# A change to a kernel

A Trainium2 kernel in Tile. Each change is traced through the code before it is run; then its result is given, and at the end why.

## The inputs

From the reference program:

~~~python
D_MODEL = 1024
BATCH = 1
SEQ = 1024
DEPTH = 2
CTX_LEN = 256
GRID_W = 64
N_MIXERS = 3
MIXER_POOL = 0
MIXER_ATTN = 1
MIXER_RET = 2
POOL_WINDOWS = (2, 4, 8, 16)
POOL_GROUP = D_MODEL // 4
ATTN_HEADS = 8
ATTN_KV_HEADS = 2
ATTN_HEAD_DIM = D_MODEL // ATTN_HEADS
ATTN_GROUP = ATTN_HEADS // ATTN_KV_HEADS
Q_BLOCK = 128
ROPE_THETA = 10000.0
RET_HEADS = 4
RET_DK = D_MODEL // RET_HEADS
RET_DV = 2 * D_MODEL // RET_HEADS
RET_CHUNK = 128
D_FF = 2816
CONV_WIDTH = 3
EPS = 1e-6
kernel_name = 'hybrid_pool_gqa_retention_convffn_dit'
_drawn_inputs = setup_inputs
def setup_inputs(seed: int = 0) -> dict:
    key = jax.random.key(seed)
    ks = jax.random.split(key, 22)
    n_pool, n_attn, n_ret = _layer_counts()
    d = D_MODEL
    def nrm(k, shape):
        return jax.random.normal(k, shape, jnp.float32)
    def w(k, shape, fan_in, gain=1.0):
        return nrm(k, shape) * (gain * fan_in ** -0.5)
    def ones_noise(k, shape):
        return 1.0 + 0.05 * nrm(k, shape)
    decay_base = jnp.asarray(np.log(2.0 ** (5 + np.arange(RET_HEADS)) - 1.0).astype(np.float32))
    return {
        'x': nrm(ks[0], (BATCH, SEQ, d)),
        'c': nrm(ks[1], (BATCH, d)),
        'ctx': nrm(ks[2], (BATCH, CTX_LEN, d)),
        'c_ctx': nrm(ks[3], (d,)),
        'ada_w': w(ks[4], (DEPTH, d, 6 * d), d, 0.5),
        'ada_b': 0.01 * nrm(ks[5], (DEPTH, 6 * d)),
        'norm_w': ones_noise(ks[6], (DEPTH, 2, d)),
        'pool_w': w(ks[7], (n_pool, 4, POOL_GROUP, POOL_GROUP), POOL_GROUP),
        'pool_b': 0.01 * nrm(ks[8], (n_pool, d)),
        'pool_scale': ones_noise(ks[9], (n_pool, d)),
        'attn_w_qkv': w(ks[10], (n_attn, d, (ATTN_HEADS + 2 * ATTN_KV_HEADS) * ATTN_HEAD_DIM), d),
        'attn_q_gain': ones_noise(ks[11], (n_attn, ATTN_HEAD_DIM)),
        'attn_k_gain': ones_noise(ks[12], (n_attn, ATTN_HEAD_DIM)),
        'attn_w_o': w(ks[13], (n_attn, ATTN_HEADS * ATTN_HEAD_DIM, d), ATTN_HEADS * ATTN_HEAD_DIM),
        'ret_w_in': w(ks[14], (n_ret, d, 2 * RET_HEADS * RET_DK + 2 * RET_HEADS * RET_DV), d),
        'ret_decay_logit': decay_base[None, None, :] + 0.1 * nrm(ks[15], (n_ret, 2, RET_HEADS)),
        'ret_gn_w': ones_noise(ks[16], (n_ret, RET_HEADS * RET_DV)),
        'ret_w_out': w(ks[17], (n_ret, RET_HEADS * RET_DV, d), RET_HEADS * RET_DV),
        'ffn_w_up': w(ks[18], (DEPTH, d, 2 * D_FF), d),
        'ffn_conv_w': w(ks[19], (DEPTH, CONV_WIDTH, 2 * D_FF), CONV_WIDTH),
        'ffn_conv_b': 0.01 * nrm(ks[20], (DEPTH, 2 * D_FF)),
        'ffn_w_down': w(ks[21], (DEPTH, D_FF, d), D_FF),
    }
def setup_inputs(seed=0):
    import zlib
    import numpy as np
    out = dict(_drawn_inputs(seed))
    spreads = {}
    factors = {'ctx': 8.0,
     'c_ctx': 3.441,
     'ada_b': 3.839,
     'pool_b': 8.0,
     'pool_scale': 3.914,
     'attn_q_gain': 8.0,
     'attn_k_gain': 8.0,
     'ffn_conv_b': 8.0}
    for name, (base, spread) in spreads.items():
        noise = np.random.default_rng([zlib.crc32(name.encode()), seed]).standard_normal(out[name].shape)
        drawn = base * np.exp(spread * noise) if base else spread * noise
        out[name] = __import__('jax').numpy.asarray(drawn.astype(out[name].dtype))
    for name, factor in factors.items():
        out[name] = (out[name] * factor).astype(out[name].dtype)
    return out
~~~

## The kernel

This version passes the check below. Parts that the changes do not touch are left out, as marked.

~~~python
from contextlib import ExitStack
import numpy as np
import concourse.bass as bass
import concourse.tile as tile
from concourse import mybir
from concourse.masks import make_identity
from concourse._compat import with_exitstack
F32 = mybir.dt.float32
F32R = mybir.dt.float32r
AF = mybir.ActivationFunctionType
ALU = mybir.AluOpType
AX = mybir.AxisListType
PSUM = bass.MemoryType.PSUM
DRAM = bass.MemoryType.DRAM
P = 128
D = 1024
KT = D // P
LAT = 1024
CTX = 256
TOK = LAT + CTX
NT = TOK // P
NLT = LAT // P
# ... lines 23 to 31 left out
SEGS = ((0, LAT), (LAT, CTX))
# ... lines 33 to 39 left out
def _rope_table():
    pos = np.arange(LAT)
# ... lines 42 to 47 left out
def _band_table():
# ... lines 49 to 51 left out
    for g, w in enumerate(WINDOWS):
# ... lines 53 to 64 left out
def backbone(ctx: ExitStack, tc: tile.TileContext, io, out: bass.AP):
# ... lines 66 to 70 left out
    x1_d = dram.tile([TOK, D], F32, name="x1_d")
    x2_d = dram.tile([LAT, D], F32, name="x2_d")
    g0_d = [dram.tile([P, TOK], F32, name=f"g0_d{j}") for j in range(NJ)]
    sg0_d = [dram.tile([2, P, LAT], F32, name=f"sg0_d{f}") for f in range(NJ // 2)]
    tw0_d = [dram.tile([2, P, D], F32, name=f"tw0_d{f}") for f in range(NJ // 2)]
    row_d = dram.tile([4, D], F32, name="row_d")
    nc.alloc_sbuf_tensor("arena", [P, HEAP * 256], F32)
    arena0 = nc.sbuf_base - HEAP * 1024
    cp = ctx.enter_context(tc.tile_pool(name="const", bufs=1))
    pp = ctx.enter_context(tc.tile_pool(name="psum", bufs=1, space=PSUM))
    ident = cp.tile([P, P], F32, name="ident")
    ones = cp.tile([P, 2, 32], F32, name="ones")
    c_t = cp.tile([P, KT, 32], F32, name="c_t")
# ... lines 84 to 86 left out
    mod = cp.tile([P, 2, 6, 2, KT], F32, name="mod")
    eps = cp.tile([P, 1], F32, name="eps")
    pick = cp.tile([P, 2, 4], F32R, name="pick")
    part = cp.tile([P, 6], F32, name="part")
# ... lines 91 to 94 left out
    psum = pp.tile([P, 8 * 512], F32, name="psum")
    def at(kb, *shape, r=False):
        n, o = int(np.prod(shape)), int(round(kb * 1024))
        key = o, n, r
        if key not in placed:
            placed[key] = nc.alloc_sbuf_tensor_at(
                f"a{o}_{n}{'r' if r else ''}", [P, n], F32R if r else F32, offset=arena0 + o).ap()
        v = placed[key]
# ... lines 103 to 107 left out
    class Ring:
        def __init__(self, items):
            self.items, self.n = list(items), 0
        def __call__(self):
            self.n += 1
            return self.items[(self.n - 1) % len(self.items)]
    def bank(b):
        return psum[:, b * 512 : (b + 1) * 512]
    tm_lat, tm_ctx = at(TM, NLT, D), at(TM + 4 * NLT, NT - NLT, D)
    def tm(i, *cut):
        v = tm_lat[:, i] if i < NLT else tm_ctx[:, i - NLT]
        return v[:, cut[0] : cut[1]] if cut else v
    def tm_pair(i):
        return tm_lat[:, i : i + 2] if i < NLT else tm_ctx
    make_identity(nc, ident)
    nc.vector.memset(eps, EPS)
# ... lines 124 to 126 left out
    nc.gpsimd.memset(c_t, 0.0)
    def split(hi, lo, src, lo_eng=None):
        nc.scalar.copy(hi, src)
        (lo_eng or nc.gpsimd).tensor_tensor(out=lo, in0=src, in1=hi.bitcast(F32), op=ALU.subtract)
    def mm3(ps, lh, ll, rh, rl, first, last, shared=False):
        nc.tensor.matmul(ps, lh, rh, start=first, stop=False, skip_group_check=shared)
        nc.tensor.matmul(ps, lh, rl, start=False, stop=False, skip_group_check=shared)
        nc.tensor.matmul(ps, ll, rh, start=False, stop=last, skip_group_check=shared)
    def rstd_a(ss, n_mean, r):
        nc.scalar.activation(r, ss, AF.Sqrt, scale=1.0 / n_mean, bias=eps)
    def rstd_b(ss, n_mean, m, r, t):
        nc.vector.tensor_scalar(out=m, in0=ss, scalar1=1.0 / n_mean, scalar2=EPS, op0=ALU.mult, op1=ALU.add)
        nc.vector.reciprocal(r, r)
        nc.vector.scalar_tensor_tensor(out=t, in0=m, scalar=-0.5, in1=r, op0=ALU.mult, op1=ALU.mult)
        nc.vector.tensor_tensor(out=t, in0=t, in1=r, op=ALU.mult)
        nc.vector.scalar_tensor_tensor(out=r, in0=t, scalar=1.5, in1=r, op0=ALU.add, op1=ALU.mult)
    def rstd_from(ss, n_mean, m, r, t):
        rstd_a(ss, n_mean, r)
        rstd_b(ss, n_mean, m, r, t)
    todo = []
    def on(t, *fns):
        for fn in fns:
            todo.append((t, len(todo), fn))
    raw = Ring(at(160 + 4 * q, D) for q in range(4))
    dts = [(at(10 * k, TOK, r=True), at(10 * k + 5, TOK, r=True)) for k in range(KT)]
    pwl = [(at(o, 4, 2, 256, r=True), at(o + 8, 4, 2, 256, r=True)) for o in (80, 120)]
    pwr = at(144, 4, 2, 256)
    bands = [at(112 + 2.125 * v, BAND) for v in range(3)]
    scaled = [at(112 + 2.125 * (3 + i), BAND) for i in range(NT)]
    edges = at(139.75, EDGE)
    rcc, r0 = (at(157 + 0.5 * q, P) for q in range(2))
    gateb, gates, poolb = (at(153 + q, 256) for q in range(3))
    r1, rc = at(152, P), [at(152.5 + 0.5 * q, P) for q in range(4)]
    arow0 = Ring(at(158 + q, 256) for q in range(2))
    mixrow = [at(96 + 4 * s, D) for s in range(2)]
# ... lines 162 to 168 stand in the diff
    nc.vector.tensor_reduce(out=part[:, 0:4], in_=idg[:, 0:4], axis=AX.X, op=ALU.add)
    nc.vector.tensor_tensor(out=part[:, 4:5], in0=part[:, 2:3], in1=part[:, 3:4], op=ALU.add)
    nc.vector.tensor_tensor(out=part[:, 5:6], in0=part[:, 0:1], in1=part[:, 1:2], op=ALU.add)
    nc.vector.tensor_tensor(out=part[:, 5:6], in0=part[:, 5:6], in1=part[:, 4:5], op=ALU.subtract)
    def row_parts(x, hi, y, to):
# ... lines 174 to 183 stand in the diff
        if i == 2:
            nc.sync.dma_start(bands[0], io["band"][:, 0:BAND])
            nc.sync.dma_start(edges, io["band"][:, BAND : BAND + EDGE])
        if i == 0:
            nc.sync.dma_start(rcc[0:8], io["c"].rearrange("b (k p) -> (b k) p", p=P))
            nc.sync.dma_start(rcc[8:16], io["c_ctx"].rearrange("(k p) -> k p", p=P))
    def rows_load():
        nc.sync.dma_start(r0[0:48], ada_b_rows(io, 0))
        nc.sync.dma_start(r0[48:80], io["norm_w"].rearrange("l s (k p) -> (l s k) p", p=P))
    def group_load(n):
        dst, src, c = ((poolb, io["pool_b"], 0), (gateb, io["ada_b"], 2 * D), (gates, io["pool_scale"], 0))[n // 4]
        g = n % 4
        row = src[0:1, c + g * 256 : c + (g + 1) * 256]
        nc.sync.dma_start(dst[32 * g : 32 * g + 32], row.partition_broadcast(32).rearrange("p a b -> p (a b)"))
    def rows_load2():
        nc.sync.dma_start(r1[0:48], ada_b_rows(io, 1))
        for l in range(2):
            nc.sync.dma_start(rc[2 * l][0:88], io["ffn_conv_w"][l, 0:2].rearrange("t (k p) -> (t k) p", p=P))
            nc.sync.dma_start(rc[2 * l + 1][0:44], io["ffn_conv_w"][l, 2].rearrange("(k p) -> k p", p=P))
            nc.sync.dma_start(rc[2 * l + 1][44:88], io["ffn_conv_b"][l].rearrange("(k p) -> k p", p=P))
        nc.sync.dma_start(gain[:, 0], io["attn_q_gain"].partition_broadcast(P).rearrange("p a b -> p (a b)"))
        nc.sync.dma_start(gain[:, 1], io["attn_k_gain"].partition_broadcast(P).rearrange("p a b -> p (a b)"))
# ... lines 206 to 208 left out
    def queue(key, kb, fn):
        loads.append((tenant.get(kb), fn))
        tenant[kb] = key
    def pump(key=None):
        used.add(key)
        while loads and loads[0][0] in used:
            loads.pop(0)[1]()
    def queue_ada(n, kb):
        def fn():
            u, k = units0[n // KT], n % KT
            loaded[n] = at(kb, D)
            nc.sync.dma_start(loaded[n], ada_w[0, k * P : (k + 1) * P, u * D : (u + 1) * D])
        queue(n, kb, fn)
    def pw_in():
        for g in range(4):
            nc.sync.dma_start(pwr[:, g], io["pool_w"][0, g].rearrange("(k p) c -> p k c", p=P))
    adab = [cols[:, 16:64], cols[:, 112:160]]
    normw = cols[:, 64:96].rearrange("p (l s k) -> p l s k", l=2, s=2)
    def rows_in(src, a, b):
        pt, n = one(), b - a
        nc.tensor.transpose(pt[:, 0:n], src[0:n], ident[0:n, 0:n])
        nc.vector.tensor_copy(cols[:, a:b], pt[:, 0:n])
    def silu_c():
        for q in range(4):
            nc.scalar.activation(c_t[:, :, q], cols[:, 8 * (q % 2) : 8 * (q % 2) + 8], AF.Silu)
    def rows_in2():
# ... lines 235 to 238 left out
        nc.scalar.copy(cols[:, 112:160], pt[:, 0:48])
        for l in range(2):
            nc.scalar.copy(conv[l], pt[:, 64 + 176 * l : 240 + 176 * l].rearrange("p (t k) -> p t k", t=4))
    def to_row(src, n, r, ps, stg):
        nc.tensor.transpose(ps[0 : n * KT, 0:P], src, ident)
# ... lines 244 to 247 left out
    def ada_mm(n):
        wt, k, ps = loaded.pop(n), n % KT, bank(7)[:, 0:256]
        for j in range(4):
            nc.tensor.matmul(
                ps[32 * j : 32 * j + 32], c_t[:, k, :], wt[:, j * 256 : (j + 1) * 256],
                start=k == 0, stop=k == KT - 1, tile_position=(0, 32 * j))
        pump(n)
# ... lines 255 to 258 left out
    def ada_row(row=None, on_act=False):
        row = arow0() if row is None else row
        if on_act:
            nc.scalar.copy(row, bank(7)[:, 0:256])
# ... lines 263 to 266 left out
    def ada_turn(u, pt):
        ptv = turned_rows(arows.pop(), pt)
        bias = adab[0][:, u * 8 : u * 8 + 8].rearrange("p (j b) -> p b j", b=2)
        for s in range(2):
            nc.vector.tensor_tensor(
                out=mod[:, 0, u, s].rearrange("p (j b) -> p b j", b=2), in0=ptv[:, :, :, s], in1=bias, op=ALU.add)
    def scale_cols(l, sub, streams):
        for s in range(streams):
            m = mod[:, l, 3 * sub + 1, s]
            nc.vector.scalar_tensor_tensor(
                out=m, in0=m, scalar=1.0, in1=normw[:, l, sub], op0=ALU.add, op1=ALU.mult)
    ss, mm_, rs, tt_ = (st[:, q, 0:NT] for q in range(4))
    def square(i, out_, on_act):
        if on_act:
            nc.scalar.activation(out_, tm(i), AF.Square, accum_out=ss[:, i : i + 1])
        else:
            nc.vector.scalar_tensor_tensor(
                out=out_, in0=tm(i), scalar=1.0, in1=tm(i), op0=ALU.mult, op1=ALU.mult, accum_out=ss[:, i : i + 1])
    def rstd_of(a, b):
        rstd_from(ss[:, a:b], D, mm_[:, a:b], rs[:, a:b], tt_[:, a:b])
    def make_bands():
        o = 0
        for v in (1, 2):
            eng = nc.vector if v == 1 else nc.gpsimd
            eng.tensor_copy(bands[v], bands[0])
            for g, w in enumerate(WINDOWS):
                n = w // 2 if v == 1 else w // 2 - 1
                q = BOFF[g] + (w // 2 - 1 if v == 1 else P)
                if n:
                    eng.tensor_copy(bands[v][:, q : q + n], edges[:, o : o + n])
                o += n
    def scale_band(i):
        v = 1 if i in (0, NLT) else 2 if i in (NLT - 1, NT - 1) else 0
        nc.vector.tensor_scalar(out=scaled[i], in0=bands[v], scalar1=rs[:, i : i + 1], scalar2=1.0,
                                op0=ALU.mult, op1=ALU.mult)
    def window(kt, o, n):
        g = kt // 2
        w = WINDOWS[g]
        so, sn = next((a, m) for a, m in SEGS if a <= o < a + m)
        tiles = list(range(o // P, (o + n) // P))
        tiles += [i for i in (tiles[0] - 1, tiles[-1] + 1) if so <= i * P < so + sn]
        parts = []
        for i in tiles:
            first = i * P - w // 2 + 1
# ... lines 311 to 354 stand in the diff
        for s in range(2):
            sh = mod[:, 0, 0, s]
            for g, w in enumerate(WINDOWS):
                k2 = slice(2 * g, 2 * g + 2)
                nc.vector.tensor_scalar(out=zs[:, k2, s], in0=sh[:, k2], scalar1=float(w), scalar2=1.0 / w,
                                        op0=ALU.mult, op1=ALU.mult)
            nc.vector.tensor_tensor(out=zs[:, :, s], in0=zs[:, :, s], in1=sh, op=ALU.subtract)
        nc.vector.tensor_copy(zs[:, :, 2:4], zs[:, :, 0:2])
    def shift_b(ps):
        for b in range(2):
            for g in range(4):
                nc.tensor.matmul(ps[32 * g : 32 * g + 32, 0:256], zs[:, 2 * g + b], pwr[:, g, b],
                                 start=b == 0, stop=b == 1, tile_position=(0, 32 * g))
        nc.vector.tensor_tensor(out=row_x, in0=ps[:, 0:256], in1=poolb, op=ALU.add)
        row_parts(row_x, row_hi, row_y, bias_t)
    def square2(i):
        square(i, junk2, True)
    def keep(i):
        nc.sync.dma_start(x1_d[i * P : (i + 1) * P], tm(i))
    def norm2(i, on_act=False):
        if on_act:
            nc.scalar.activation(xh2[i], tm(i), AF.Copy, scale=rs[:, i : i + 1])
# ... lines 377 to 386 stand in the diff
            loads.append((None, rows_load))
        if n == 7:
# ... lines 389 to 438 stand in the diff
    hfr = Ring(at(120 + q, CTX) for q in range(4))
    def h2_at(o, k):
        return tuple(h[k // (KT // 2)][:, k % (KT // 2)] if o == 512 else h[:, k] for h in h2[o])
    T3 = 0.648
    def hl(kb, *shape):
        n = int(np.prod(shape)) / 256
        return at(kb, *shape, r=True), at(kb + n, *shape, r=True)
    def play(pe, acts):
        acts = sorted(acts, key=lambda a: a[0])
        t = n = 0
        for dur, fn in pe:
            while n < len(acts) and acts[n][0] <= t + 1e-6:
                acts[n][1]()
                n += 1
            fn()
            t += dur
        for _, fn in acts[n:]:
            fn()
    def span(pe):
        return sum(d for d, _ in pe)
    NH2, HC = NJ // 2, 512
    def tt2(o, x, y, op):
        return lambda: nc.vector.tensor_tensor(out=o, in0=x, in1=y, op=op)
    def sums_load(src, dst):
        nc.sync.dma_start(dst.rearrange("p a b -> p (a b)"), src)
    def kept(dst, wa, wb):
        return [lambda q=q, w=w: nc.sync.dma_start(dst[q], w.rearrange("p a b -> p (a b)")) for q, w in enumerate((wa, wb))]
    def units_sums(dst, wa, wb, swap=False):
        (a11, a21), (a12, a22) = ((w[:, swap], w[:, 1 - swap]) for w in (wa, wb))
        return [tt2(a22, a21, a22, ALU.add), tt2(a21, a11, a21, ALU.subtract), tt2(a11, a22, a11, ALU.subtract),
                tt2(a12, a12, a11, ALU.subtract)], kept(dst, wa, wb)
    def weights_sums(dst, wa, wb):
        b11, b12, b21, b22 = wa[:, 0], wa[:, 1], wb[:, 0], wb[:, 1]
        return [tt2(b11, b12, b11, ALU.subtract), tt2(b12, b22, b12, ALU.subtract), tt2(b22, b22, b11, ALU.subtract),
                tt2(b21, b21, b22, ALU.subtract)], kept(dst, wa, wb)
    def side_sums(w_dn, g_d, tw_d, sg_d, swap):
        r = [([w_dn[f], w_dn[f + NH2]], lambda wa, wb, f=f: weights_sums(tw_d[f], wa, wb)) for f in range(NH2)]
        u = [([g_d[f][:, 0:LAT], g_d[f + NH2][:, 0:LAT]], lambda wa, wb, f=f: units_sums(sg_d[f], wa, wb, swap)) for f in range(NH2)]
        return r[:-1] + u + r[-1:]
    HK = KT // 2
    last = NJ - 1
    co = LAT
# ... lines 481 to 487 left out
    slots = [(at(o, HK, P, r=True), at(o + 2, HK, P, r=True)) for o in (152, 156, 80, 84, 88, 92, 120, 124, 208, 212)]
# ... lines 489 to 491 left out
    place = {(j, op): slots[((0, 1, 8, 9), (2, 3, 4, 5))[j][n]] for j in range(2) for n, op in enumerate(PLAIN)}
    place.update({(j, op): slots[(8 * (j - 2) + n) % 10] for j in range(2, NJ) for n, op in enumerate(OPS)})
    sfa, sfb = at(128, HK, P), at(130, HK, P)
    s1c0, vsum0, rsum0 = [at(52, 512), at(132, 512)], at(48, 512), at(50, 512)
    cs0, csc = (at(32, LAT), at(36, LAT)), (at(134, CTX), at(135, CTX))
    cs_early = at(112, LAT), at(116, LAT)
    wr0 = {}
    def w0_load(j):
        for part in range(2):
            wr0[j, part] = at(raw_kb[2 * (j % 2) + part], KT, P)
            c = part * DFF + j * P
            nc.sync.dma_start(wr0[j, part], w_up0[:, :, c : c + P])
    def w0_make(j, op):
# ... lines 505 to 508 left out
        src = {"a11": a11, "a12": a12, "a21": a21, "a22": a22, "s1": sfa, "s2": sfb, "s3": sfa, "s4": sfb}[op]
        if op == "s2":
            tt(sfa, a21, a22, ALU.add)
            tt(sfb, sfa, a11, ALU.subtract)
        elif op == "s3":
            tt(sfa, a11, a21, ALU.subtract)
        elif op == "s4":
            tt(sfb, a12, sfb, ALU.subtract)
        split(*place[j, op], src)
# ... lines 518 to 521 left out
    def ctx_ps(j, value):
        if j > 1:
            return bank(7)[:, CTX * value : CTX * value + CTX]
        return bank(((6, 2), (4, 5))[j][value])[:, 0:CTX]
    def step0(j, p):
        wh, wl = place[j, STEP[p]]
        if isinstance(p, int):
            (xhi, xlo), ps, first, n = x0[p], bank(banks0(j)[p]), p in (1, 6, 3, 7), 512
        else:
            q = int(p[1] == "b")
            (xhi, xlo), n, first = half_of(co, q), CTX, not q
            ps = ctx_ps(j, p[0] == "V")
        last_ = isinstance(p, int) or not first
        def mm(k):
            mm3(ps, wh[:, k], wl[:, k], xhi[:, k], xlo[:, k], first and not k, last_ and k == HK - 1, True)
        return [(T3 * n / 512, lambda k=k: mm(k)) for k in range(HK)]
    def plain0(j, half, o):
        ps = bank(((0, 4), (2, 6))[j][half] + o // 512)
        def mm(k):
            wh, wl = place[j, PLAIN[2 * half + k // HK]]
            mm3(ps, wh[:, k % HK], wl[:, k % HK], *h2_at(o, k), not k, k == KT - 1)
        return [(T3, lambda k=k: mm(k)) for k in range(KT)]
    def plus(out_, ps, other):
        nc.vector.tensor_tensor(out=out_, in0=ps, in1=other, op=ALU.add)
    def conv_ops(l, j, half, dst, src, n):
        cv, f = conv[l], half * NJ + j
        def ident():
            nc.scalar.activation(dst, src, AF.Identity, scale=cv[:, 1, f : f + 1], bias=cv[:, 3, f : f + 1])
        def tap(t):
            d = t - 1
            lo, hi = max(0, -d), min(n, n - d)
            nc.vector.scalar_tensor_tensor(out=dst[:, lo:hi], in0=src[:, lo + d : hi + d], scalar=cv[:, t, f : f + 1],
                                           in1=dst[:, lo:hi], op0=ALU.mult, op1=ALU.add)
        r = [ident, lambda: tap(0), lambda: tap(2)]
        return r if half else r + [lambda: nc.scalar.activation(dst, dst, AF.Silu)]
    def timed(t, gaps, fns):
        return [(t + g, fn) for g, fn in zip(gaps, fns)]
    def gated(j, c0, c1, a):
        n = c0.shape[1]
        nc.vector.tensor_tensor(out=c1, in0=c0, in1=c1, op=ALU.mult)
        nc.sync.dma_start(g0_d[j][:, a : a + n], c1)
    def ctx_acts(j, tg, tv, silu=1.5):
        r = timed(tg, (0.1, 0.6, 1.0, silu), conv_ops(0, j, 0, csc[0], ctx_ps(j, 0), CTX))
        r += timed(tv, (0.1, 0.6, 1.0), conv_ops(0, j, 1, csc[1], ctx_ps(j, 1), CTX))
        return r + [(max(tv + 1.6, tg + silu + 0.1), lambda: gated(j, *csc, LAT))]
    def lat_acts(j, t12, t21, tg, silu=3.8, value=0.9):
        g, v = 1024 * (j % 2), (6 if j == 1 else 4) * 512
        cs = cs0 if j else cs_early
        r = timed(t12, (0.8, 1.8, 2.8, silu), conv_ops(0, j, 0, cs[0], psum[:, g : g + LAT], LAT))
        r += timed(t21, (value, value + 1, value + 2), conv_ops(0, j, 1, cs[1], psum[:, v : v + LAT], LAT))
        return r + [(tg, lambda: gated(j, *cs, 0))]
    def up0_acts(j, end):
# ... lines 574 to 577 left out
        value = max(end.get((j + 1, 1), 0) - t21, 0.9)
        tg = max(t21 + value + 3.2, end.get((j + 1, 6), 0) + 0.1)
        sums = [
            (end[j, 1] - 0.06, lambda: nc.scalar.copy(s1c0[j % 2], b0)),
            (end[j, 6], lambda: plus(vsum0, bx, s1c0[j % 2])),
            (end[j, 5], lambda: plus(rsum0, bx, s1c0[j % 2])),
            (end[j, 7], lambda: plus(b3, b2, rsum0)),
            (t12, lambda: plus(b1, b1, rsum0)),
            (t21, lambda: plus(b2, b2, vsum0)),
        ]
        return sums + lat_acts(j, t12, t21, tg, value=value) + ctx_acts(j, end[j, "Gb"], end[j, "Vb"])
    def queue_up(j):
        for p in range(2):
            def fn(p=p):
                wr0[j, p] = at(raw_kb[2 * (j % 2) + p], KT, P)
                c = p * DFF + j * P
                nc.sync.dma_start(wr0[j, p], w_up0[:, :, c : c + P])
            queue((j, p), raw_kb[2 * (j % 2) + p], fn)
    queue_up(0)
    for n in range(5 * KT, 6 * KT):
        queue_ada(n, raw_kb[(n + 2) % 4])
    queue_up(1)
    queue_up(2)
    pump()
    def made(j, ops, free=()):
        for op in ops:
            w0_make(j, op)
        for p in free:
# ... lines 606 to 613 stand in the diff
        for q in range(n // P):
            nc.tensor.transpose(pt[:, q * P : (q + 1) * P], xh2[a + q][:, kt * P : (kt + 1) * P], ident)
        s = 0 if o < LAT else 1
        sc, sh = mod[:, 0, 4, s, kt : kt + 1], mod[:, 0, 3, s, kt : kt + 1]
        hi, lo = h2_at(o, kt)
        f = feat0[o][kt // HK][:, kt % HK] if o < LAT else hfr()
        if kt % 2 and o == 0:
            nc.scalar.activation(f, pt[:, 0:n], AF.Identity, scale=sc, bias=sh)
        else:
            nc.vector.tensor_scalar(out=f, in0=pt[:, 0:n], scalar1=sc, scalar2=sh, op0=ALU.mult, op1=ALU.add)
        if o == LAT and kt < 3:
            nc.vector.tensor_scalar(out=hi, in0=pt[:, 0:n], scalar1=sc, scalar2=sh, op0=ALU.mult, op1=ALU.add)
        else:
            nc.scalar.activation(hi, pt[:, 0:n], AF.Identity, scale=sc, bias=sh)
        eng = nc.vector if kt % 2 else nc.gpsimd
        eng.tensor_tensor(out=lo, in0=f, in1=hi.bitcast(F32), op=ALU.subtract)
    def ada_last(k):
        ada_mm(5 * KT + k)
        if k == KT - 1:
            ada_row(at(144, 256))
    def t0_subs(q):
        b11, b21, b12, b22 = (h[:, q] for o in (0, 512) for h in feat0[o])
        for o, x, y in ((b11, b12, b11), (b12, b22, b12), (b22, b22, b11), (b21, b21, b22)):
            nc.vector.tensor_tensor(out=o, in0=x, in1=y, op=ALU.subtract)
    def t0_hi(m):
        nc.scalar.copy(t_sp[m][0], t_f32[m])
    def t0_lo(m):
        nc.vector.tensor_tensor(out=t_sp[m][1], in0=t_f32[m], in1=t_sp[m][0].bitcast(F32), op=ALU.subtract)
    t3 = Ring(bank(b) for b in (1, 3, 5))
    turns = [(0.22, lambda kt=kt: turn_h2(co, kt, t3())) for kt in range(KT)]
    turns += [(0.44, lambda kt=kt, o=o: turn_h2(o, kt, t3())) for o in (0, 512) for kt in range(KT)]
    ada5 = [(0.5, lambda k=k: ada_last(k)) for k in range(KT)]
    ada5_rows = [(0.2, lambda: ada_turn(5, bank(7)[:, 256:512])), (0.1, lambda: to_row(mod[:, 0, 5], 2, 0, bank(7), at(145, P)))]
    pe, end, use = turns[:3], {}, {}
    rest = turns[3:]
    def put(items, j=None, p=None, every=0, also=()):
        also = list(also)
        t0 = span(pe)
        for n, item in enumerate(items):
            pe.append(item)
            if every and rest and n % every == every - 1:
                pe.append(rest.pop(0))
            if also:
                pe.append(also.pop(0))
        t1 = span(pe) + 0.05
        if p is not None:
            end[j, p] = t1
            if j:
                op = STEP[p]
                use[j, op] = min(t0, use.get((j, op), (t0,))[0]), t1
# ... lines 664 to 671 left out
    assert not rest
# ... lines 673 to 686 left out
    acts = [(1, lambda: rstd_of(4, NLT))] + [(2, lambda i=i: norm2(i, i > 5)) for i in range(4, NLT)]
    acts += [(t_man, lambda: ctx.enter_context(tc.manual_schedule()))]
    acts += [(t_lat + 0.01 * q, lambda q=q: t0_subs(q)) for q in range(HK)]
    acts += [(t_lat + 2 + n, lambda m=m: t0_hi(m)) for n, m in enumerate((1, 0, 2, 3))]
    acts += [(t_lat + 6 + n, lambda m=m: t0_lo(m)) for n, m in enumerate((1, 0, 2, 3))]
    for j, t in ((0, end0), (1, end1)):
        acts += ctx_acts(j, end[j, "Gb"], end[j, "Vb"], max(1.5, j * (end[2, 1] - end[j, "Gb"]))) + lat_acts(j, t - 0.7 + 1.3 * j, t - 0.7, t + 4 + 6 * j, 3.8 + 4.5 * j)
    acts += [(t_raw + 0.1 * n, lambda op=op: w0_make(1, op)) for n, op in enumerate(PLAIN)]
    t_made = 0
    for j in range(2, NJ):
        if j < last:
            acts.append((max(t_made, use[j, "a11"][0] - 9) + 0.01, lambda j=j: w0_load(j + 1)))
        for n, op in enumerate(OPS):
# ... lines 700 to 708 left out
    sums0.insert(NH2 - 1, sums0.pop())
    def sums0_acts(n, t_load, t_make, gap, t_keep, wab=sum0):
        rows_, make = sums0[n]
        fns, stores = make(*wab)
        r = [(t_load + 0.01 * q, lambda r=r, w=w: sums_load(r, w)) for q, (r, w) in enumerate(zip(rows_, wab))]
        return r + [(t_make + gap * m, fn) for m, fn in enumerate(fns)] + [(t_keep + 0.1 * q, fn) for q, fn in enumerate(stores)]
    for j in range(2, NJ):
        acts += sums0_acts(j - 2, end.get((j - 1, 7), end1 + 2) + 0.1, end[j, 6] + 0.15, 0.01, end[j, 6] + 7)
    PRODUCTS = (1, 6, 2, 7, 5, 4, 3)
# ... lines 718 to 720 left out
    def units_at(g_d, sg_d, first):
        h = [slice(o, o + HC) for o in (first, HC - first)]
        k = [slice(HC * (q ^ (first > 0)), HC * (q ^ (first > 0)) + HC) for q in range(2)]
# ... lines 724 to 726 left out
    def weights_at(w_dn, tw_d):
        a, b = slice(0, HC), slice(HC, D)
# ... lines 729 to 732 left out
    wdc = Ring((at(a, D, r=True), at(b, D, r=True)) for a, b in ((152, 156), (80, 84), (88, 92), (120, 124)))
    gdc_raw = Ring(at(108 + q, CTX) for q in range(4))
    gdc = Ring(hl(136 + 2 * q, CTX) for q in range(4))
    wgd0 = Ring((hl(a, HC), hl(b, HC)) for a, b in ((64, 68), (112, 116), (88, 92), (120, 124), (80, 84)))
    x0_in, t0_out = Ring(at(o, HC) for o in (76, 78, 128, 130)), Ring(at(o, HC) for o in (142, 144))
    g2rows = [at(72, D), at(56, D)]
    d0_raw, d0 = {}, {}
    def d0_load(n, parts=(0, 1)):
        if n < len(seq0):
            p, f = seq0[n]
            ctx_ = p == "ctx"
            if 0 in parts:
                r = raw()
                d0_raw[n] = [r, None] if ctx_ else [r[:, 0:HC], r[:, HC:D]]
                nc.sync.dma_start(d0_raw[n][0], w_dn0[f] if ctx_ else W0_AT[p](f))
            if 1 in parts:
                if ctx_:
                    d0_raw[n][1] = gdc_raw()
                nc.sync.dma_start(d0_raw[n][1], g0_d[f][:, LAT:TOK] if ctx_ else G0_AT[p](f))
    def d0_split(n):
        if n < len(seq0):
            w, u = d0_raw.pop(n)
            ws, gs = (wdc(), gdc()) if seq0[n][0] == "ctx" else wgd0()
            split(*gs, u, nc.vector)
            split(*ws, w, nc.vector if seq0[n][0] == "ctx" and n > 3 else None)
# ... lines 758 to 761 left out
    def d0_item(n, a):
        p, f = seq0[n]
        def mm():
            (wh, wl), (gh, gl) = d0[n]
            if p == "ctx":
                t, c = a // 2 * P, a % 2 * HC
                mm3(bank(BX[a]), gh[:, t : t + P], gl[:, t : t + P], wh[:, c : c + HC], wl[:, c : c + HC], f == 0, f == last, True)
            else:
                mm3(bank(BANKS0[p][a]), gh[:, a * P : (a + 1) * P], gl[:, a * P : (a + 1) * P], wh, wl,
# ... lines 771 to 776 left out
    def cut0(i, half):
        return tm(i, half * HC, (half + 1) * HC), g2rows[int(i >= NLT)][:, half * HC : (half + 1) * HC]
    def d0_out(i, half, b, add=False):
        v, g2 = cut0(i, half)
        if add:
            nc.vector.tensor_tensor(out=v, in0=bank(b), in1=v, op=ALU.add)
        nc.vector.tensor_tensor(out=v, in0=v if add else bank(b), in1=g2, op=ALU.mult)
        nc.gpsimd.tensor_tensor(out=v, in0=v, in1=xin0[i, half], op=ALU.add)
    def u20_out(i):
        v, g2 = cut0(i, 1)
        nc.vector.tensor_tensor(out=v, in0=v, in1=g2, op=ALU.mult)
# ... lines 788 to 824 left out
    def ada_cols(u, row, pt, streams):
        ptv = turned_rows(row, pt)
        bias = adab[1][:, u * 8 : u * 8 + 8].rearrange("p (j b) -> p b j", b=2)
# ... lines 828 to 862 left out
    def wq_split(cg, q, eng=None):
        hi, lo = (w[:, 2 * q : 2 * q + 2] for w in wq[cg])
# ... lines 865 to 868 left out
        nc.scalar.activation(xh, tm(i), AF.Square, accum_out=st[:, 0, i : i + 1])
# ... lines 870 to 872 left out
        nc.scalar.activation(xh, tm(i), AF.Copy, scale=st[:, 2, i : i + 1])
    def turn_half(i, l, sub, hf, xh, f, pt, on_act=False):
# ... lines 875 to 877 left out
        for q in range(4):
            kt = 4 * hf + q
# ... lines 880 to 886 left out
    def turn_tile(i, l, sub, xh, f, hi, lo, banks, on_act=False):
# ... lines 888 to 900 left out
    def prep_b(i, hf, pt, on_act=False):
# ... lines 902 to 904 left out
    def prep_items(i, banks, on_act=False):
# ... lines 906 to 911 left out
        ps = []
# ... lines 913 to 923 left out
    def shape_qk(i, which, part):
# ... lines 925 to 938 left out
        eng = nc.gpsimd if which == "q" else nc.vector
# ... lines 940 to 945 left out
    def rope_ops(i, which):
# ... lines 947 to 952 left out
        eng = nc.gpsimd if which == "q" else nc.vector
# ... lines 954 to 1017 left out
    for a in range(4):
        lo, hi, d = a, 4 + a, 2.6 * a + 0.05
# ... lines 1020 to 1107 left out
        nc.scalar.activation(pb, pb, AF.Exp, scale=-1.0, bias=s_[:, 0:1], accum_out=s_[:, 1:2])
# ... lines 1109 to 1133 left out
    def v_split(k, eng=None):
# ... lines 1135 to 1167 left out
    NTOT = NU * NT
# ... lines 1169 to 1176 left out
    slots = [n for n in range(NT, NTOT) if n % NT in (4, 8)]
# ... lines 1178 to 1183 left out
        for fn in ada_reduce(u) if k == KT - 1 else ():
# ... lines 1185 to 1218 left out
        for fn in extra.get(n, ()):
# ... lines 1220 to 1230 left out
        ps = mmb()
# ... lines 1232 to 1238 left out
    def turn3(i):
# ... lines 1240 to 1242 left out
        hi, lo = (h[:, :, (i % 4) * P : (i % 4 + 1) * P] for h in h3[i // 4 * 512])
# ... lines 1244 to 1249 left out
    HK = KT // 2
# ... lines 1251 to 1270 left out
        for part in range(2):
# ... lines 1272 to 1291 left out
        (hi, lo), src = (gate_of(j), wraw[j, 0]) if which == 5 else (
            sums_of(j)[which], sf_of(j)[which] if which < 4 else wraw[j, 1][:, HK:])
# ... lines 1294 to 1303 left out
    def product(j, p):
# ... lines 1305 to 1308 left out
        ps, first = bank(banks_of(j)[p]), p in (1, 6, 3, 7)
# ... lines 1310 to 1314 left out
        ps = bank((0, 4)[half] + o // 512)
# ... lines 1316 to 1319 left out
    def up_acts(j, end):
# ... lines 1321 to 1323 left out
        def ident(half):
            f = half * NJ + j
            src = psum[:, b[1] * 512 : (b[1] + 2) * 512] if half == 0 else psum[:, 4 * 512 : 6 * 512]
            nc.scalar.activation(cs1[half], src, AF.Identity, scale=cv[:, 1, f : f + 1], bias=cv[:, 3, f : f + 1])
        def tap(half, t):
# ... lines 1329 to 1331 left out
            lo, hi = max(0, -d), min(LAT, LAT - d)
# ... lines 1333 to 1371 left out
        eng.tensor_tensor(out=tsp[m][1], in0=tfs[m], in1=tsp[m][0].bitcast(F32), op=ALU.subtract)
# ... lines 1373 to 1394 left out
    for fn in w_sums(1)[2:]:
# ... lines 1396 to 1422 left out
    for j in range(2, NJ):
# ... lines 1424 to 1431 left out
        else:
            hi, lo = ([lambda j=j, w=w, h=h: split_parts(j, w)[h]() for w in range(6)] for h in range(2))
# ... lines 1434 to 1459 left out
    seq = [(p, f) for p in PRODUCTS for f in range(NH2)]
# ... lines 1461 to 1493 left out
        ps, o, g2 = bank(BANKS[{(0, 0): 2, (1, 1): 5, (1, 0): 4}[row, half]][a]), stage(), g2r[:, half * HC : (half + 1) * HC]
# ... lines 1495 to 1552 left out
def kernel(**inputs):
# ... lines 1554 to 1560 left out
    for name, a in given.items():
        arrays[f"in_{name}_dram"] = a
        io[name] = nc.dram_tensor(f"in_{name}_dram", a.shape, mybir.dt.from_np(a.dtype), kind="ExternalInput").ap()
# ... lines 1564 to 1568 left out
~~~

## The check

Each version is built for the chip and then run in the instruction-level simulator with its race detector on. The run must end, and the outputs must be finite and agree with the reference within bounds. A version can fail by a data race, a semaphore race, a deadlock, NaN or inf, wrong values, a read of memory that it has not written, or a refusal by the build. The simulator fills memory that was never written with NaN and refuses most reads of bytes that still belong to an earlier tile. Tile gives a tile its slot at its first write; tiles of one tag take their slots in the order in which the code first writes them, while other ready work may be reordered; a deadlock over slots is found when the kernel is built.

## Change 1, to the kernel above

~~~diff
--- before.py
+++ after.py
@@ -162,7 +162,7 @@
     junk2 = at(144, D)
     xh2 = [at(o, D) for o in (112, 116, 124, 100, 96, 136, 140, 148, 104, 108)]
     ys = Ring(at(o, D) for o in (148, 136))
-    one = Ring(bank(b) for b in range(7))
+    one = Ring(bank(b) for b in range(6))
     idg = ident.rearrange("p (g r) -> p r g", g=4)
     for q in range(2):
         nc.vector.tensor_tensor(out=pick[:, q], in0=idg[:, q], in1=idg[:, 2 + q], op=ALU.add)
@@ -174,10 +174,6 @@
         nc.scalar.copy(hi, x)
         nc.vector.tensor_scalar(out=y, in0=hi.bitcast(F32), scalar1=part[:, 5:6], scalar2=None, op0=ALU.mult)
         nc.vector.scalar_tensor_tensor(out=to, in0=x, scalar=part[:, 4:5], in1=y, op0=ALU.mult, op1=ALU.add)
-    def row_mm(ps, src, s, first, groups=range(4)):
-        for g in groups:
-            nc.tensor.matmul(ps[:, g * 256 : (g + 1) * 256], pick[:, s, g : g + 1].broadcast_to([P, P]), src,
-                             start=first, stop=True)
     for i in range(NT):
         src = x_in[i * P : (i + 1) * P] if i < NLT else ctx_in[(i - NLT) * P : (i - NLT + 1) * P]
         nc.sync.dma_start(tm(i), src)
@@ -311,44 +307,56 @@
             a, b = max(first, o), min(i * P + P + w // 2, o + n)
             if a < b:
                 parts.append((i, a, b, BOFF[g] - first))
-        ps = one()
+        ps = wps[kt, o] = one()
         for q, (i, a, b, sh) in enumerate(parts):
             nc.tensor.matmul(ps[:, a - o : b - o], tm(i, kt * P, (kt + 1) * P), scaled[i][:, a + sh : b + sh],
                              start=q == 0, stop=q == len(parts) - 1, skip_group_check=True)
+    wps = {}
+    def window_hi(kt, o, n):
+        nc.scalar.copy(dts[kt][0][:, o : o + n], wps[kt, o][:, 0:n])
+    def window_lo(kt, o, n):
         hi, lo = (d[:, o : o + n] for d in dts[kt])
-        split(hi, lo, ps[:, 0:n], nc.vector)
-    def fold_scale(s, kt):
+        nc.vector.tensor_tensor(out=lo, in0=wps.pop((kt, o))[:, 0:n], in1=hi.bitcast(F32), op=ALU.subtract)
+    def fold_hi(s, kt):
+        g, b = divmod(kt, 2)
+        nc.scalar.activation(pwl[s][0][:, g, b], pwr[:, g, b], AF.Copy, scale=mod[:, 0, 1, s, kt : kt + 1])
+    def fold_lo(s, kt):
         g, b = divmod(kt, 2)
         hi, lo, a = pwl[s][0][:, g, b], pwl[s][1][:, g, b], mod[:, 0, 1, s, kt : kt + 1]
-        nc.scalar.activation(hi, pwr[:, g, b], AF.Copy, scale=a)
         nc.vector.scalar_tensor_tensor(out=lo, in0=pwr[:, g, b], scalar=a, in1=hi.bitcast(F32),
                                        op0=ALU.mult, op1=ALU.subtract)
-    pairs = Ring(psum[:, q * D : (q + 1) * D] for q in range(2))
+    pairs = Ring(psum[:, q * D : (q + 1) * D] for q in range(3))
     gate_t, bias_t = at(156, 256, r=True), at(143, 256, r=True)
     row_x, row_hi, row_y = at(140, 256), at(141, 256, r=True), at(142, 256)
     def gate_rows():
-        x = row_x
-        nc.vector.tensor_tensor(out=x, in0=bank(7)[:, 0:256], in1=gateb, op=ALU.add)
-        nc.vector.tensor_tensor(out=x, in0=x, in1=gates, op=ALU.mult)
-        row_parts(x, row_hi, row_y, gate_t)
-    def gate_in(s):
-        row_mm(psum[:, 4 * 512 : 6 * 512], gate_t, s, True)
-        for c, b in ((0, 4), (512, 5)):
-            nc.scalar.copy(mixrow[s][:, c : c + 512], bank(b))
-    def mix(i):
+        nc.vector.tensor_tensor(out=row_x, in0=bank(7)[:, 0:256], in1=gateb, op=ALU.add)
+        nc.vector.tensor_tensor(out=row_x, in0=row_x, in1=gates, op=ALU.mult)
+        row_parts(row_x, row_hi, row_y, gate_t)
+    def gate_mm(s, h):
+        for g in range(2):
+            nc.tensor.matmul(bank(6)[:, g * 256 : (g + 1) * 256],
+                             pick[:, s, 2 * h + g : 2 * h + g + 1].broadcast_to([P, P]), gate_t, start=True, stop=True)
+    def gate_in(s, h):
+        nc.scalar.copy(mixrow[s][:, h * 512 : (h + 1) * 512], bank(6))
+    def mix(i, part):
         s = int(i >= NLT)
-        ps = pairs()
-        for g in range(4):
+        if not part:
+            mixps[i] = pairs()
+        ps = mixps[i]
+        if part == 2:
+            for g in range(4):
+                nc.tensor.matmul(ps[:, g * 256 : (g + 1) * 256], pick[:, s, g : g + 1].broadcast_to([P, P]), bias_t,
+                                 start=False, stop=True, skip_group_check=True)
+            return
+        for g in (2 * part, 2 * part + 1):
             for b in range(2):
                 hi, lo = (d[:, i * P : (i + 1) * P] for d in dts[2 * g + b])
-                mm3(ps[:, g * 256 : (g + 1) * 256], hi, lo, pwl[s][0][:, g, b], pwl[s][1][:, g, b], b == 0, False)
-            row_mm(ps, bias_t, s, False, (g,))
-        mixps[i] = ps
+                mm3(ps[:, g * 256 : (g + 1) * 256], hi, lo, pwl[s][0][:, g, b], pwl[s][1][:, g, b], b == 0 and g % 2 == 0, False, True)
     mixps = {}
-    def mix_out(i, eng):
+    def mix_out(i):
         y = ys()
         nc.vector.tensor_tensor(out=y, in0=mixps.pop(i), in1=mixrow[int(i >= NLT)], op=ALU.mult)
-        eng.tensor_tensor(out=tm(i), in0=tm(i), in1=y, op=ALU.add)
+        nc.vector.tensor_tensor(out=tm(i), in0=tm(i), in1=y, op=ALU.add)
     zs = at(152, KT, 32)
     def shift_a():
         nc.gpsimd.memset(zs, 0.0)
@@ -377,10 +385,10 @@
         else:
             nc.vector.tensor_scalar(out=xh2[i], in0=tm(i), scalar1=rs[:, i : i + 1], scalar2=None, op0=ALU.mult)
     def arrive(n):
-        return 15.3 + 1.33 * n + 2.7 * (n >= KT)
+        return 20.4 + 1.33 * n + 2.7 * (n >= KT)
     raw_kb = (160, 164, 168, 172)
     tenant.update({kb: "windows" for kb in (112, 116)})
-    slots = 3 * (raw_kb + (96, 100, 104, 108)) + raw_kb + (104, 108, 112, 116) + 2 * raw_kb
+    slots = 3 * (raw_kb + (96, 100, 104, 108)) + 2 * (raw_kb + (104, 108, 112, 116))
     for n in range(5 * KT):
         queue_ada(n, slots[n])
         if n == 1:
@@ -389,50 +397,82 @@
             loads.append((None, pw_in))
         if 8 <= n < 20:
             loads.append((None, lambda n=n: group_load(n - 8)))
-    on(3.4, lambda: rows_in(rcc, 0, 16), silu_c, lambda: nc.scalar.activation(tt_[:, 0:1], c_t[:, 0, 0:1], AF.Sqrt, scale=0.0, bias=eps))
-    on(7, make_bands)
-    on(21, lambda: rows_in(r0, 16, 96))
+    on(3.4, lambda: rows_in(rcc, 0, 16))
+    on(5.6, silu_c, lambda: nc.scalar.activation(tt_[:, 0:1], c_t[:, 0, 0:1], AF.Sqrt, scale=0.0, bias=eps))
+    on(9.2, make_bands)
     junk = Ring(at(64 + 4 * q, D) for q in range(4))
-    for i in range(NT):
-        on(4 + 1.46 * i + 0.8 * (i > 2), lambda i=i: square(i, junk(), i % 2 == 0))
-    on(10.6, lambda: rstd_of(0, 4))
-    on(11.9, lambda: rstd_of(4, 5))
-    on(20.5, lambda: rstd_of(5, NT))
-    for i in range(NT):
-        on(11.2 if i < 4 else 12.6 if i == 4 else 22.5, lambda i=i: scale_band(i))
-    for kt in range(KT):
-        on(12.8 + 1.4 * kt, lambda kt=kt: window(kt, 0, 512))
-        on(24.5 + 1.7 * kt, lambda kt=kt: window(kt, 512, 512))
-        on(38 + 1.2 * kt, lambda kt=kt: window(kt, LAT, CTX))
-    on(47.7, lambda: pump("windows"))
-    for n in range(5 * KT):
-        on(arrive(n), lambda n=n: ada_mm(n))
+    for i, (t, on_act) in enumerate(((3.3, 1), (7.1, 0), (9, 1), (10.6, 0), (12.1, 1), (14, 1), (15.2, 1), (16.4, 0), (17, 1), (19.2, 0))):
+        on(t, lambda i=i, on_act=on_act: square(i, junk(), on_act))
+    def rstd_at(ta, tb, a, b):
+        cut = [v[:, a:b] for v in (ss, mm_, rs, tt_)]
+        on(ta, lambda: rstd_a(cut[0], D, cut[2]))
+        on(tb, lambda: rstd_b(cut[0], D, *cut[1:]))
+    rstd_at(11.9, 12, 0, 4)
+    rstd_at(13.3, 14.9, 4, 5)
+    rstd_at(17.7, 18, 5, NLT)
+    rstd_at(20.4, 20.7, NLT, NT)
+    for i, t in enumerate((13.1, 13.2, 13.3, 13.4, 15.8, 18.9, 19, 19.1, 21.6, 21.7)):
+        on(t, lambda i=i: scale_band(i))
+    on(24, lambda: rows_in(r0, 16, 96))
+    MIXED = (0, 1, 8, 9, 2, 3, 4, 5, 6, 7)
+    seq = [("w", kt, o, n) for o, n in ((0, 512), (512, 512), (LAT, CTX)) for kt in range(KT)]
+    seq += [("m", i, part) for i in MIXED for part in range(3)]
+    t = n = 0
+    ended = {}
+    t = 14
+    for e in seq:
+        while n < 5 * KT and max(arrive(n), 0 if n % KT else ended.get(n - 1, 0) + 0.8) <= t:
+            on(t, lambda n=n: ada_mm(n))
+            t, n = t + 0.57, n + 1
+            ended[n - 1] = t
+        if e[0] == "w":
+            on(t, lambda e=e: window(*e[1:]))
+            t += 1.75 if t < 17 else 0.97 * e[3] / 512
+            on(t, lambda e=e: window_hi(*e[1:]))
+            on(t + 0.6, lambda e=e: window_lo(*e[1:]))
+            if e[1:3] == (KT - 1, LAT):
+                on(t, lambda: pump("windows"))
+                wend = t
+        else:
+            if e[2] == 2 and e[1] == MIXED[0]:
+                t = max(t, ended[2 * KT - 1] + 5.8)
+            on(t, lambda e=e: mix(*e[1:]))
+            t += (1.43, 1.43, 0.48)[e[2]]
+            ended["mix", e[1]] = t
+    assert n == 5 * KT
     for q, u in enumerate(units0[:5]):
-        t = arrive(KT * q + 7) + 0.1
+        t = ended[KT * q + 7] + 0.1
         if u == 2:
             on(t, gate_rows)
-            on(t + 1.3, *(lambda s=s: gate_in(s) for s in range(2)))
+            for m in range(4):
+                on(t + 1.7 + 0.85 * m, lambda m=m: gate_mm(*divmod(m, 2)))
+                on(t + 2 + 0.85 * m, lambda m=m: gate_in(*divmod(m, 2)))
+            gated_at = t + 3.7
+            on(t + 18, rows_load2)
             continue
         on(t, lambda q=q: ada_row(on_act=q > 2))
-        on(t + 1.3, lambda u=u, q=q: ada_turn(u, bank(6)))
-    on(arrive(7) + 1.5, lambda: scale_cols(0, 0, 2))
-    for s in range(2):
-        for kt in range(KT):
-            on((29.5, 48)[s] + 0.4 * kt, lambda s=s, kt=kt: fold_scale(s, kt))
-    t = arrive(15) + 1.9
+        on(t + 0.4, lambda u=u, q=q: ada_turn(u, bank(6)))
+    t = ended[7] + 1.3
+    on(t, lambda: scale_cols(0, 0, 2))
+    for m in range(2 * KT):
+        s, kt = divmod(m, KT)
+        t_ = (max(t, arrive(KT) - 1.2) if not s else wend + 1) + 0.45 * kt
+        on(t_, lambda s=s, kt=kt: fold_hi(s, kt))
+        on(t_ + 0.4, lambda s=s, kt=kt: fold_lo(s, kt))
+    t = ended[15] + 1.3
     on(t, shift_a)
-    on(t + 2.5, lambda: shift_b(bank(6)))
-    on(arrive(23) + 8, rows_load2)
-    on(72, rows_in2)
-    on(arrive(31) + 1.5, lambda: scale_cols(0, 1, 2))
-    for n, i in enumerate((0, 1, 8, 9, 2, 3, 4, 5, 6, 7)):
-        t = 48.5 + (5.6 * n if n < 4 else 21.5 + 3.4 * (n - 4))
-        on(t, lambda i=i: mix(i))
-        on(t + 5, lambda i=i: mix_out(i, nc.gpsimd))
-        on(t + 7, lambda i=i: square2(i), lambda i=i: keep(i))
-    on(75.5, lambda: rstd_of(8, 10), lambda: norm2(8, True), lambda: norm2(9, True))
-    for q in range(2):
-        on(80 + 4 * q, lambda q=q: rstd_of(2 * q, 2 * q + 2), *(lambda i=i: norm2(i, True) for i in (2 * q, 2 * q + 1)))
+    on(t + 2.3, lambda: shift_b(bank(6)))
+    on(82, rows_in2)
+    on(ended[31] + 1.3, lambda: scale_cols(0, 1, 2))
+    for n, i in enumerate(MIXED):
+        t = max(ended["mix", i] + 0.1, gated_at + 2.5 * n)
+        on(t, lambda i=i: mix_out(i))
+        on(t + 2.5, lambda i=i: square2(i))
+        on(max(t + 4, ended[5 * KT - 9] + n), lambda i=i: keep(i))
+        if i in (9, 1, 3):
+            a, t = i - 1, max(t + 3.9, ended[5 * KT - 1] + 2 * (i == 1))
+            rstd_at(t, t + 0.3, a, i + 1)
+            on(t + 1.3, lambda a=a: norm2(a, True), lambda a=a: norm2(a + 1, True))
     h2 = {0: (at(0, KT, 512, r=True), at(16, KT, 512, r=True)),
           512: tuple([at(o + 8 * q, KT // 2, 512, r=True) for q in range(2)] for o in (32, 48)),
           LAT: (at(64, KT, CTX, r=True), at(72, KT, CTX, r=True))}
@@ -606,8 +646,9 @@
             pump((j, p))
     on(83, lambda: made(0, ("a11", "a12"), (0,)))
     on(84, lambda: made(0, ("a21", "a22"), (1,)))
-    for _, _, fn in sorted(todo, key=lambda e: e[:2]):
-        fn()
+    with tc.manual_schedule():
+        for _, _, fn in sorted(todo, key=lambda e: e[:2]):
+            fn()
     def turn_h2(o, kt, pt):
         n = 512 if o < LAT else CTX
         a = o // P
~~~

### Trace

1. Hunks in order.
- `one` now cycles banks 0-5 (was 0-6). `row_mm` goes.
- `window` keeps its bank in `wps[kt, o]`; `window_hi`/`window_lo` evacuate separately. `fold_scale` becomes `fold_hi`/`fold_lo`. `pairs` has three pairs (banks 0-5). The gate goes through bank 6 by halves. `mix` has parts 0, 1, 2 with one start per bank. `mix_out` is all VectorE.
- `arrive` starts at 20.4; `slots` for n=24..39 become two rounds of raw_kb, 104, 108, 112, 116.
- The `on(...)` timetable is rebuilt by a loop over `seq`.
- The todo list is traced inside `tc.manual_schedule()`.

2. Accumulation. `b == 0 and g % 2 == 0` gives one start per bank: g=0 in the pair's first bank, g=2 in its second. By the Trainium skill's PSUM page, start clears the whole 2 KiB bank's bits over the written quadrants, so g=1, b=0 finds clear bits and overwrites columns 256..511. b=1 and part 2 (`start=False`) then add. The sums are right if nothing else writes the bank between parts.
`gate_mm` starts twice in bank 6 on disjoint columns with complete products; data stays intact.

3. Does the split window evacuation survive bank reuse? Dependencies follow tracing order, so the times need running. From t=14: w0 →15.75, w1 →17.5, w2 18.47, w3 19.44, w4 20.41; ada0 (20.4) →20.98, w5 21.95, ada1 22.52, w6 23.49, ada2 24.06, w7 25.03, ada3 25.60, w8 26.57, ada4-5 27.71, w9 28.68, ada6 29.25, w10 30.22, ada7 30.79. w11-w14 →34.67, ada8-9 35.81, w15 36.78, ada10 37.35. The context windows take 0.485 each: w16 37.835, ada11 38.405, w17-18 39.375, ada12 39.945, w19 40.43, ada13 41.0, w20-21 41.97, ada14 42.54, w22 43.025, w23 43.51 = wend. ada15 (43.05) →44.08. The reuse distance is six calls, over 2.4 of time against a delay of 0.6.

4. The join with the first mix is the tight spot. Calls of `one`: rows_in(rcc) is call 0, rows_in(r0) at 24 is call 8 (bank 2), so w22 is call 24 (bank 0) and w23 call 25 (bank 1). `mix(0,0)` writes bank 0 at 44.08; `window_lo` of w22 is traced at 43.625. `mix(0,1)` writes bank 1 at 46.65 and w23's lo is at 44.11. Both reads come first, that of w22 thanks to ada15.

5. Are inputs ready? Squares 0..3 (last 10.6) precede 11.9; 4 at 12.1 precedes 13.3; 5..7 precede 17.7; 8 and 9 precede 20.4. scaled[4] is written at 15.8, yet the first window is at 14. For w=2, tile 4 has `first` = 512, so a=b=512 and no part; kt=2 (w=4) is at 17.5. scaled[5..7] at 18.9-19.1 serve w8 at 25.03, and scaled[8], [9] at 21.6-21.7 serve w16. This closes.

6. Folding. scale_cols at 32.09 follows ada_turn at 31.29, and the folds for s=0 start at 32.54. s=1 starts at 44.51, after every window, so pwl[1] (120..136) does not destroy `scaled`; mix 8 comes at 55.98. shift_b at 47.68 makes bias_t before mix 0 part 2, which is forced to 44.08+5.8 = 49.88.

7. Mixes and pairs. mix 0 ends 50.36; ended[23]=55.50; mix 1 ends 55.98; mix 8 62.74; mix 9 starts 62.74 on pair 0 and ends 68.36; mix 2 starts 68.93 (pair 1), mix 3 74.55 (pair 2), mix 4 78.46 (pair 0), mix 5 81.80 (pair 1), mix 6 85.14, mix 7 88.48.
gated_at = 55.6+3.7 = 59.3. mix_out: 0 at 59.3, 1 at 61.8, 8 at 64.3, 9 at 68.46, 2 at 74.08, 3 at 78.56. Each precedes the reuse of its pair.

8. Gate row. gate_mm at 57.3, 58.15, 59.0, 59.85 and copies at 57.6, 58.45, 59.3, 60.15 alternate on bank 6. Row s=0 is complete before 59.3, row s=1 before 64.3. ada_turn on bank 6 comes at 31.29, 44.58 and 65.81, never inside a gate pair. mixrow at 96 and 100 is written after ada20 and ada21 (50.36, 52.36).
In bank 7, gate_rows at 55.6 precedes ada24 at 57.41; the other `ada_row` calls at +0.1 precede the +0.8 hold for k=0.

9. DMA slots. Each queued load waits for the previous tenant: n=30, 31 for "windows" (pumped at wend), n=32..35 for 24..27, n=36..39 for 28..31. All have lower numbers, so `loaded.pop(n)` finds its entry. `assert n == 5 * KT` holds: ended[39]=76.55.
norm2(8), (9) write 104/108 at 77.85, after ada36-37; norm2(0), (1) write 112/116 at 79.85, after ada38-39. norm2(2), (3) at about 83.8 write 124 and 100, dead since mix 9 and mix_out(9). keep(8) and keep(9) (68.3, 72.46) precede made at 83-84. ys at 148 follows the last pwr read, at 47.68. rows_load2 at 73.6 writes 152..154.5 after gateb/gates were read at 55.6.

10. rows_in2 at 82. Its transposes go into `pt`, whose definition is in lines 235-238, left out. At 82 mix 5 is between part 0 (81.80, bank 2) and part 1 (83.23, bank 3). If `pt` were `one()`, it would be call 26, bank 26 % 6 = 2, and would overwrite mix 5's first half. With a fixed bank 6 it is free, as no turn or gate is live. The printed lines do not show which, so it remains the main risk rather than a finding.

11. Manual schedule. Engines are held to tracing order. Every dependency points backwards in that order, including sync DMAs whose tenants were consumed earlier, so no cycle arises. The later `tc.manual_schedule()` is entered after this block closes.
VectorE reads at most one PSUM operand in `window_lo` and `mix_out`. Whether a hidden line still calls `row_mm` is not visible. How the arena's overlapping views are tracked is not visible either.

12. Forecast: no printed line leads to a failure. The riskiest printed access is mix(0,0) on bank 0, closed by ada15's insertion putting it at 44.08 after `window_lo` at 43.625. The remaining doubt is the bank of rows_in2, which would give wrong values. A pass is the more likely result.

Verdict before the run: it passes the check (chance of passing: 68 in 100).

### Result

The version passed the check. It also gave the right result on a Trainium2 chip.

## Why change 1 passed

A near version read memory that it had not written, or went out of bounds:

~~~text
RuntimeError: Attempt to read data for sbuf tensor a127744_538_167 (id: 54) accessed memory that's uninitialized
~~~

From that version to this one (the hunks that bear on the fault; 8 others are left out):

~~~diff
--- before.py
+++ after.py
@@ -414,5 +412,5 @@
     rstd_at(17.7, 18, 5, NLT)
     rstd_at(20.4, 20.7, NLT, NT)
-    for i, t in enumerate((13.1, 13.5, 14, 14.4, 15.8, 18.9, 19, 19.1, 21.6, 21.7)):
+    for i, t in enumerate((13.1, 13.2, 13.3, 13.4, 15.8, 18.9, 19, 19.1, 21.6, 21.7)):
         on(t, lambda i=i: scale_band(i))
     on(24, lambda: rows_in(r0, 16, 96))
~~~

The place where this could most easily have broken is the first window under program order. The todo loop traces its entries in sorted order, and `with tc.manual_schedule():` wraps it, so a reader is traced, and on its engine issued, in the order of the listed times. The first window is put at `t = 14`, and `window(0, 0, 512)` reads `scaled[0]` to `scaled[3]`. The line `for i, t in enumerate((13.1, 13.2, 13.3, 13.4, 15.8, ...))` writes those four by 13.4, after the `rstd_at(11.9, 12, 0, 4)` parts that feed them.

The near version had `(13.1, 13.5, 14, 14.4, ...)`. `scaled[3]` came at 14.4, after its reader at 14. `scaled[2]` tied at 14 but was appended to `todo` first. The message names `a127744_538_167`. 127744 / 1024 is 124.75, which is 112 + 2.125 * 6, and `scaled` index i sits at 112 + 2.125 * (3 + i), so i = 3. 538 is the length of one band tile. No other printed view has that offset.

`scaled[4]` at 15.8 is safe: for w = 2, tile 4 has `first` = 512, so a = b = 512 and no part; the first w = 4 window is at 17.5.

The rule comes from the code (sorted order) and from the message: bytes must be written before a read in that order.

The trace in hindsight. Right forecast, but step 5 skipped the deciding pair. It checked `scaled[4]` to `scaled[9]` against their windows and the squares of tiles 0 to 3, yet never set `scaled[0..3]` (13.1 to 13.4) against the window at 14. Step 12 named bank 0 as the riskiest access instead; that closure (43.625 before 44.08) recounts correctly.

False in step 5: "w8 at 25.03". ada3 is inserted there, so w8 is traced at 25.60; the conclusion stands.

False in step 9: "the last pwr read, at 47.68". The last `fold_lo` is at 44.51 + 3.15 + 0.4 = 48.06, still before the first `ys` write at 59.3.

Incomplete in step 8: the list of `ada_turn` calls on bank 6 leaves out the one for q = 4, at 76.55 + 0.5 = 77.05. It comes after the last gate copy at 60.15, so the conclusion stands.

Step 10 rested on left-out lines for `pt`; the pass shows no damage but not which bank. Step 11's doubts about hidden `row_mm` calls and arena tracking met no failure.

To carry over. When a change puts a timed list of instructions under a manual schedule, set the listed time of each operand's writer against its first reader, starting with the very first reader, and decode the buffer offsets to be sure which tile is meant.
